# A change to a kernel

A Trainium2 kernel in raw Bass. Each change is traced through the code before it is run; then its result is given, and at the end why.

## The inputs

From the reference program:

~~~python
D_MODEL = 2048
BATCH = 1
SEQ = 128
DEPTH = 1
DEC_BATCH = 1
DEC_SEQ = 512
PAST_LEN = 128
GRID_W = 64
MIX_WIDTH = D_MODEL
GLA_WIDTH = MIX_WIDTH // 2
POOL_WIDTH = MIX_WIDTH - GLA_WIDTH
GLA_HEADS = 4
GLA_DV = GLA_WIDTH // GLA_HEADS
GLA_DK = GLA_DV // 2
GLA_KEY_WIDTH = GLA_HEADS * GLA_DK
GLA_GATE_RANK = 16
GLA_GATE_TEMP = 16.0
GLA_CHUNK = 64
POOL_WINDOWS = (2, 4, 8, 16)
POOL_GROUPS = len(POOL_WINDOWS)
POOL_GROUP_DIM = POOL_WIDTH // POOL_GROUPS
D_FF = ((8 * D_MODEL + 2) // 3 + 255) // 256 * 256
ALPHA = (2 * DEPTH) ** 0.25
BETA = (8 * DEPTH) ** -0.25
LN_EPS = 1e-5
Q_OFF = 0
K_OFF = Q_OFF + GLA_KEY_WIDTH
V_OFF = K_OFF + GLA_KEY_WIDTH
G_OFF = V_OFF + GLA_WIDTH
AF_OFF = G_OFF + GLA_WIDTH
AB_OFF = AF_OFF + GLA_GATE_RANK
P_OFF = AB_OFF + GLA_GATE_RANK
IN_WIDTH = P_OFF + POOL_WIDTH
kernel_name = 'hymba_gla_pool_dit_step'
_drawn_inputs = setup_inputs
def setup_inputs(seed: int = 0) -> dict:
    key = jax.random.key(seed)
    ks = jax.random.split(key, 22)
    nrm = lambda k, shape, s: jax.random.normal(k, shape, jnp.float32) * s
    return {
        'x_prompt': nrm(ks[0], (BATCH, SEQ, D_MODEL), 1.0),
        'x_sample': nrm(ks[1], (DEC_BATCH, DEC_SEQ, D_MODEL), 1.0),
        'state_gla': nrm(ks[2], (DEPTH, 2, DEC_BATCH, GLA_HEADS, GLA_DK, GLA_DV), 0.5),
        'c': nrm(ks[3], (DEC_BATCH, D_MODEL), 1.0),
        'c_ctx': nrm(ks[4], (D_MODEL,), 1.0),
        'ln_in_g': 1.0 + nrm(ks[5], (D_MODEL,), 0.05),
        'ln_in_b': nrm(ks[6], (D_MODEL,), 0.02),
        'w_ada': nrm(ks[7], (DEPTH, D_MODEL, 6 * D_MODEL), 0.5 * D_MODEL ** -0.5),
        'b_ada': nrm(ks[8], (DEPTH, 6 * D_MODEL), 0.02),
        'w_in': nrm(ks[9], (DEPTH, D_MODEL, IN_WIDTH), D_MODEL ** -0.5),
        'w_a2': nrm(ks[10], (DEPTH, 2, GLA_GATE_RANK, GLA_KEY_WIDTH), GLA_GATE_RANK ** -0.5),
        'b_a': nrm(ks[11], (DEPTH, 2, GLA_KEY_WIDTH), 0.5),
        'gla_norm_g': 1.0 + nrm(ks[12], (DEPTH, GLA_WIDTH), 0.05),
        'w_pool': nrm(ks[13], (DEPTH, POOL_GROUPS, POOL_GROUP_DIM, POOL_GROUP_DIM), POOL_GROUP_DIM ** -0.5),
        'pool_scale': 1.0 + nrm(ks[14], (DEPTH, POOL_WIDTH), 0.1),
        'w_out': nrm(ks[15], (DEPTH, MIX_WIDTH, D_MODEL), BETA * MIX_WIDTH ** -0.5),
        'ln1_g': 1.0 + nrm(ks[16], (DEPTH, D_MODEL), 0.05),
        'ln1_b': nrm(ks[17], (DEPTH, D_MODEL), 0.02),
        'w_gu': nrm(ks[18], (DEPTH, D_MODEL, 2 * D_FF), D_MODEL ** -0.5),
        'w_down': nrm(ks[19], (DEPTH, D_FF, D_MODEL), BETA * D_FF ** -0.5),
        'ln2_g': 1.0 + nrm(ks[20], (DEPTH, D_MODEL), 0.05),
        'ln2_b': nrm(ks[21], (DEPTH, D_MODEL), 0.02),
    }
def setup_inputs(seed=0):
    import zlib
    import numpy as np
    out = dict(_drawn_inputs(seed))
    spreads = {}
    factors = {'state_gla': 8.0,
     'gla_norm_g': 21.546,
     'pool_scale': 5.799,
     'ln1_b': 2.814,
     'ln2_b': 2.772}
    for name, (base, spread) in spreads.items():
        noise = np.random.default_rng([zlib.crc32(name.encode()), seed]).standard_normal(out[name].shape)
        drawn = base * np.exp(spread * noise) if base else spread * noise
        out[name] = __import__('jax').numpy.asarray(drawn.astype(out[name].dtype))
    for name, factor in factors.items():
        out[name] = (out[name] * factor).astype(out[name].dtype)
    return out
~~~

## The kernel

This version passes the check below. Parts that the changes do not touch are left out, as marked.

~~~python
import numpy as np
import concourse.bass as bass
from concourse import mybir
F32 = mybir.dt.float32
F32R = mybir.dt.float32r
U32 = mybir.dt.uint32
ALU = mybir.AluOpType
ACT = mybir.ActivationFunctionType
P = 128
D = 2048
KT = D // P
N_PROMPT, N_SAMPLE = 128, 512
T = N_PROMPT + N_SAMPLE
TT = T // P
HALF = T // 2
GRID_W = 64
ROWS = N_SAMPLE // GRID_W
HEADS, DK, DV = 4, 128, 256
# ... lines 19 to 25 left out
GROUPW = 256
D_FF = 5632
FB = D_FF // P
ALPHA = 2.0 ** 0.25
# ... lines 30 to 36 stand in the diff
def unit_plan():
    plan = [("a", 0, 0, A_OFF)]
    def head(h):
        return [("q", h, 0, h * DK), ("k", h, 0, KEYW + h * DK),
                ("v", h, 0, V_OFF + h * DV), ("v", h, 1, V_OFF + h * DV + P)]
    def gate(h):
        return [("g", h, 0, G_OFF + h * DV), ("g", h, 1, G_OFF + h * DV + P)]
    plan += head(0)
    for h in range(1, HEADS):
        plan += gate(h - 1) + head(h)
    plan += [("p", j // 2, j % 2, P_OFF + j * P) for j in range(8)]
    plan += gate(HEADS - 1)
    return plan
PLAN = unit_plan()
assert len(PLAN) == N_IN
KG_ORDER = (2, 3, 0, 1)
C_IDENT, C_TRI, C_ONES, C_IND = 0, 128, 384, 512
C_EPS = 516
# ... lines 55 to 67 left out
L_QE, L_KE, L_ST, L_O, L_AT, L_WA = 4480, 5120, 5760, 8320, 9600, 10240
L_PA, L_PB, L_PC, L_POOLED, L_RC, L_WP, L_STAGE = 10496, 11280, 11920, 12560, 13840, 14480, 14992
PAD = 8
PROW = GRID_W + 2 * PAD
# ... lines 72 to 78 stand in the diff
N_DG = FB // DG
HK = KT // 2
VER = HK * HALF
QUAD = HK * P
B11, B21, B22, T2, T3, T4, T1, B12 = range(8)
X_SLOT = {B21: 0, B22: 2, T2: 1, T3: 3}
SLOT_AFTER = (B21, T2, B22, T3)
PLAIN = 2
N_PLAIN, ITEMS = 8 * PLAIN, 6 * PLAIN
N_PROD = N_PLAIN + 7 * (FB - PLAIN)
N_ITEM = N_PROD - N_PLAIN + ITEMS
A11, A12, A21, A22, S1 = range(5)
W_OF = (A11, A12, A12, A11, A21, A22, S1)
# ... lines 92 to 98 stand in the diff
    if a < HK:
        return HK + (a - 4 if engine == "v" else a), 0
    return (a - HK if engine == "v" else a), 1
def prod_of(n):
    return PLAIN + (n - N_PLAIN) // 7, (n - N_PLAIN) % 7
LOW = 16384
PRO_ROW, PRO_TMP = 0, 1024
H_RING, H_ROW = 0, 2048
# ... lines 107 to 109 left out
STEP = 2048
SECTIONS = ((1, SC), (0, SH))
FIRST_STEPS = 32
RING = 3
# ... lines 114 to 119 left out
def make_schedule():
    steps = []
    for n, (kind, h, j, _) in enumerate(PLAN):
# ... lines 123 to 127 left out
    where = {(k, h, j): n for n, (k, h, j, _) in enumerate(PLAN)}
# ... lines 129 to 179 left out
    for kind, a, b, _ in SCHEDULE:
# ... lines 181 to 186 left out
STAGE_AT = {key: i for i, key in enumerate(STAGE)}
# ... lines 188 to 200 left out
def backbone(nc, x_all, state_gla, w_ada, w_in_b, wa2, w_pool_l, w_out, w_gu_b, w_down, consts,
             vecs, rcnt, rows, y_all, new_state):
    xn_d = nc.dram_tensor("normed_scratch", (TT, P, D), F32, kind="Internal").ap()
# ... lines 204 to 210 left out
    w_out_v = w_out.rearrange("(kg k p) (nb c) -> nb kg p k c", kg=4, k=4, p=P, nb=4)
# ... lines 212 to 216 left out
    x_hi = nc.alloc_sbuf_tensor("x_hi", [P, KT, T], F32R)
    x_lo = nc.alloc_sbuf_tensor("x_lo", [P, KT, T], F32R)
    raw_w = nc.alloc_sbuf_tensor("raw_w", [P, 2, UNIT], F32)
    w_hi = nc.alloc_sbuf_tensor("w_hi", [P, 2, UNIT], F32R)
    w_lo = nc.alloc_sbuf_tensor("w_lo", [P, 2, UNIT], F32R)
# ... lines 222 to 224 left out
    high = nc.alloc_sbuf_tensor("high", [P, HIGH], F32)
    ps = nc.alloc_psum_tensor("ps", [P, 8, 512], F32)
# ... lines 227 to 229 left out
    def cols(c, n):
        return perm[:, c:c + n]
    def lo(c, n):
        return low[:, c:c + n]
# ... lines 234 to 237 left out
    def tiles(ap, w=P):
# ... lines 239 to 249 left out
    def mv(t, i, n=1):
        return cols(C_MV + 4 * t + i, n)
# ... lines 252 to 259 left out
        src = high[:, H_RING:H_RING + STEP] if i % RING == 0 else lo(L_PA + (i % RING - 1) * STEP, STEP)
# ... lines 261 to 263 left out
    u_acc = lo(W_U, 10240).rearrange("p (t c) -> p t c", t=TT)
# ... lines 265 to 279 left out
    def whole(v, part):
        if v == B11:
            return low_r[:, X_FIRST + VER * part:X_FIRST + VER * part + VER]
        if v in X_SLOT:
            return x_flat[part][:, VER * X_SLOT[v]:VER * X_SLOT[v] + VER]
        if v == B12:
            return u_half[:, 0, HK * (1 - part):HK * (1 - part) + HK]
        return u_half[:, part, HK * (v - T4):HK * (v - T4) + HK]
# ... lines 288 to 292 left out
    def by_token(ap):
        return ap.rearrange("p (k t c) -> p k t c", k=HK, t=TT)
    h11, h12, h21, h22 = high[:, 0:VER], raw_version(T2, 0), raw_version(T3, 0), raw_version(B22)
# ... lines 296 to 328 left out
    split_done = sem("split_done")
    unit_used = sem("unit_used")
# ... lines 331 to 364 left out
    mix_split = sem("mix_split")
    u_in = [sem("u_in0"), sem("u_in1")]
    res_gain = sem("res_gain")
    gate_in = [sem("gate_in0"), sem("gate_in1")]
    out_filled = sem("out_filled")
    out_evac = sem("out_evac")
    ln1_moments = sem("ln1_moments")
    ln1_rstd = sem("ln1_rstd")
    scaled = sem("scaled")
    ln1_scale = sem("ln1_scale")
    ln1_normed = sem("ln1_normed")
    xn_out = sem("xn_out")
    turned_v = sem("turned_v")
    turned_s = sem("turned_s")
# ... lines 379 to 416 left out
    OUT_ACC = TT * 4
    FU = N_IN + N_OUT
    def hid_slot(x, j):
        return x[:, DG * (j % 4):DG * (j % 4) + DG, :]
    def hid_raw(j):
# ... lines 422 to 427 stand in the diff
        sp.dma_start(vec(0, N_VEC), vecs).then_inc(consts_in, 16)
        def load_x(t):
            if t >= 3:
                sp.wait_ge(turned, 4 * (t - 2))
# ... lines 432 to 441 left out
        def load_unit(u, src):
            if u >= 2:
                sp.wait_ge(split_done, u - 1)
            sp.dma_start(raw_w[:, u % 2, :], src).then_inc(raw_in[u % 2], 16)
# ... lines 446 to 451 left out
        load_unit(0, w_in_b[0])
# ... lines 453 to 505 left out
        def load_mix(i):
            kt = KG_ORDER[i // 4] * 4 + i % 4
            base = W_MIX + (i % 2) * 2 * T
            if i >= 2:
                sp.wait_ge(mix_split, i - 1)
            key = ("g", kt // 2, kt % 2) if kt < 8 else ("y", kt // 2 - 4, kt % 2)
            at = STAGE_AT[key]
            sp.wait_ge(spilled[at % 2], 16 * spills_before(at + 1, at % 2))
            if kt < 8:
                sp.wait_ge(o_out, 16 * (kt // 2 + 1))
            sp.dma_start(lo(base, T), mix_d[kt]).then_inc(mix_in[i % 2], 16)
# ... lines 517 to 531 stand in the diff
        for x, k in USES["poolmm", 3, 0]:
            sp.wait_ge(filled[x], k + 1)
        load_mix(0)
        load_mix(1)
# ... lines 536 to 542 stand in the diff
                    sp.wait_ge(drained[x], FILLS[x])
                sp.wait_ge(o_out, 16 * HEADS)
                sp.wait_ge(row_out, 16 * 8)
                sp.wait_ge(state_out, 16 * 2 * HEADS)
            if i in (3, 4):
                for t in range(2 * i - 6, 3 * i - 7):
                    sp.dma_start(u_acc[:, t, :], x_t[t]).then_inc(u_in[i - 3], 16)
            if i == 4:
                load_gates(0)
            if i == 5:
                sp.wait_ge(mix_split, KT)
            if i in (5, 7, 11):
                load_gates((i + 1) // 4 if i > 5 else 1)
        def load_quad(i, q):
            b = (0, 1, 0)[i] if i < 3 else i - 1
            unit, half = 2 * b + q // 2, q % 2
            if i == 0:
                sp.wait_ge(split_done, FU - 1 if q >= A21 else FU)
            elif i < 4:
                sp.wait_ge(prod_split, 4 * (i - 1) + (1, 3, 2, 4)[q])
            else:
                sp.wait_ge(prod_split, ITEMS + 7 * (b - 1 - PLAIN) + (4, 3, 5, 6)[q])
# ... lines 565 to 576 stand in the diff
                load_quad(i, q)
        def load_hid(j):
            if j < 2:
                sp.wait_ge(prod_done, N_PROD - 7 + B11 + 1)
# ... lines 581 to 587 left out
        def load_down(j):
            if j < 2:
                sp.wait_ge(prod_split, N_ITEM - 7 + (4 if j == 0 else 6))
            else:
                sp.wait_ge(split_done, FU + j - 1)
# ... lines 593 to 596 left out
        def load_down_rows(nb):
            if nb == 0:
# ... lines 599 to 601 left out
                sp.wait_ge(xn_out, 16 * TT)
# ... lines 603 to 605 left out
            sp.dma_start(u_acc[:, :, c], xn_d.rearrange("t p c -> p t c")[:, :, c]).then_inc(xn_in, 16)
# ... lines 607 to 635 left out
        for i in range(2):
            sp.wait_ge(split_done, FU + 4 * N_DG - 1 + i)
            sp.dma_start(raw_w[:, i, :], rows[4 + i:5 + i, :].to_broadcast([P, D])).then_inc(tail_rows_in, 16)
        for t in range(TT):
            sp.wait_ge(y_done, t + 1)
            sp.dma_start(y_t[t], u_acc[:, t, :]).then_inc(y_out, 16)
        sp.wait_ge(y_out, 16 * TT)
    @block.gpsimd
    def _(pool):
        nc.gpsimd.memset(cols(C_COND, 32 * KT), 0.0).then_inc(cond_zero, 1)
# ... lines 646 to 649 left out
        for b in range(PLAIN, FB):
# ... lines 651 to 654 left out
            nc.gpsimd.tensor_tensor(quad(S1), quad(A21), quad(A22), ALU.add).then_inc(s1_formed, 1)
# ... lines 656 to 670 left out
    def _(act):
        steps = [0]
        def link(ins):
            steps[0] += 1
            ins.then_inc(act_step, 1)
            act.wait_ge(act_step, steps[0])
        def split_in(u):
            s = u % 2
            act.wait_ge(raw_in[s], 16 * (u // 2 + 1))
            if u >= 2:
                act.wait_ge(unit_used, u - 1)
            nc.scalar.activation(w_hi[:, s, :], raw_w[:, s, :], ACT.Copy).then_inc(w_hi_done, 1)
# ... lines 683 to 691 left out
        def normalise(t, tile, moments_done, n):
            act.wait_ge(moments_done, n)
            deviation(t)
            nc.scalar.activation(tile, tile, ACT.Identity, bias=mv(t, 3),
                                 scale=mv(t, 2)).then_inc(normed, 1)
# ... lines 697 to 708 left out
        for q in range(4):
            first_row(2 * q)
            first_row(2 * q + 1)
            for k in range(4 * q, 4 * q + 4):
# ... lines 713 to 717 left out
                nc.scalar.activation(tmp[:, 0:N_PROMPT], xT[:, k, 0:N_PROMPT], ACT.Identity,
                                     bias=fold[:, SH, k, 0:1], scale=fold[:, SC, k, 0:1])
                nc.scalar.activation(tmp[:, N_PROMPT:T], xT[:, k, N_PROMPT:T], ACT.Identity,
                                     bias=fold[:, SH, k, 1:2], scale=fold[:, SC, k, 1:2]).then_inc(h_tmp, 1)
# ... lines 722 to 736 left out
        def evac(n):
            kind, h, j, _ = PLAN[n]
# ... lines 739 to 746 left out
            elif kind in "qk":
# ... lines 748 to 751 left out
                for half in range(2):
                    ins = nc.scalar.activation(half_of(dst, half), zin(n, half), ACT.Copy,
                                               scale=DK ** -0.5 if kind == "q" else 1.0)
# ... lines 755 to 783 left out
        for kind, a, b, uses in SCHEDULE:
# ... lines 785 to 788 left out
            elif kind == "vT":
# ... lines 790 to 794 left out
                nc.scalar.activation(tiles(lo(L_V, TT * DV), DV)[:, :, b * P:(b + 1) * P],
                                     tiles(pair(x)), ACT.Copy).then_inc(drained[x], 1)
            elif kind == "gate":
# ... lines 798 to 803 left out
                nc.scalar.activation(e, e, ACT.Ln, bias=1.0).then_inc(softplus, 1)
            elif kind == "cum":
# ... lines 806 to 811 left out
                nc.scalar.activation(lo(L_E, T), pair(x), ACT.Exp,
                                     scale=-1.0).then_inc(drained[x], 1)
# ... lines 814 to 821 left out
            elif kind == "norm":
                x, k = uses[0]
                act.wait_ge(filled[x], k + 1)
                nc.scalar.activation(lo(L_LA, T), pair(x), ACT.Ln, scale=1.0 / DV,
                                     bias=cols(C_EPS, 1)).then_inc(drained[x], 1)
                act.wait_ge(drained[x], k + 1)
                nc.scalar.activation(lo(L_LA, T), lo(L_LA, T), ACT.Exp, scale=-0.5).then_inc(rms_done, 1)
            elif kind == "poolmm":
                for blk, (x, k) in enumerate(uses):
                    i = STAGE_AT["y", a, blk]
                    stage_free(i)
                    act.wait_ge(filled[x], k + 1)
                    nc.scalar.activation(stage_slot(i), pair(x), ACT.Copy,
                                         scale=vec(V_PSC + 2 * a + blk, 1)).then_inc(drained[x], 1)
                    act.wait_ge(drained[x], k + 1)
                    act.dma_start(mix_d[8 + 2 * a + blk], stage_slot(i)).then_inc(spilled[i % 2], 16)
            elif kind == "adarow":
# ... lines 839 to 845 left out
                nc.scalar.activation(high[:, H_ROW:H_ROW + 512], ps[:, 3, :], ACT.Copy).then_inc(ada_row, 1)
# ... lines 847 to 851 left out
        split_in(N_IN + 2)
        split_in(N_IN + 3)
        for t in range(TT):
# ... lines 855 to 862 stand in the diff
                act.wait_ge(unit_used, FU - 1 if w < 2 else FU)
            else:
                act.wait_ge(prod_done, w - 3 if w < 8 else w + 1)
            if w < ITEMS:
                act.wait_ge(quad_in[PLAIN_Q[w % 4]], 16 * (w // 4 + 1))
            elif i < 2:
                act.wait_ge(quad_in[i], 16 * (b + 2))
            elif i == 2:
                act.wait_ge(s4_formed, b - PLAIN + 1)
            elif i == 3:
                act.wait_ge(s2_formed, b - PLAIN + 1)
            elif i == 4:
                act.wait_ge(s3_formed, b - PLAIN + 1)
            elif i == 5:
                act.wait_ge(quad_in[A22], 16 * (b + 2))
            else:
                act.wait_ge(s1_formed, b - PLAIN + 1)
            src = quad(PLAIN_Q[w % 4] if w < ITEMS else W_OF[i])
            nc.scalar.activation(weight(0, w), src, ACT.Copy).then_inc(prod_hi, 1)
        def round_version(out, src):
            nc.scalar.activation(out, src, ACT.Copy).then_inc(ver_hi, 1)
# ... lines 884 to 890 stand in the diff
                nc.scalar.activation(dst[:, at:at + P], src[:, 0:P], ACT.Identity, bias=fold[:, SH, kt, 0:1],
                                     scale=fold[:, SC, kt, 0:1])
            skip = P if half == 0 else 0
            nc.scalar.activation(dst[:, at + skip:at + HALF], src[:, skip:HALF], ACT.Identity,
                                 bias=fold[:, SH, kt, 1:2], scale=fold[:, SC, kt, 1:2]).then_inc(folded_s, 1)
        def silu_plain(g):
            act.wait_ge(prod_done, 4 * g + 3)
            if g >= 2:
                act.wait_ge(gated, g - 1)
# ... lines 900 to 936 stand in the diff
        act.wait_ge(t_formed, 1)
        silu_plain(0)
        prod_round(7)
        act.wait_ge(t_formed, 3)
        act.wait_ge(ver_split, 5)
        round_version(whole(T2, 0), raw_version(T2))
        act.wait_ge(t_formed, 4)
        round_version(whole(T3, 0), raw_version(T3))
        silu_plain(1)
# ... lines 946 to 948 left out
        def hid_round(j):
# ... lines 950 to 954 left out
            nc.scalar.activation(hid_slot(x_hi, j), hid_raw(j), ACT.Copy).then_inc(hid_hi, 1)
        def down_round(j):
# ... lines 957 to 961 left out
            nc.scalar.activation(w_hi[:, j % 2, :], raw_w[:, j % 2, :], ACT.Copy).then_inc(down_hi, 1)
        for n in range(9, N_PROD):
            b, i = prod_of(n)
            if n > N_PLAIN and i == 1:
# ... lines 966 to 968 left out
            if n - 1 < N_ITEM:
                prod_round(n - 1)
# ... lines 971 to 991 left out
        for t in range(TT):
            act.wait_ge(moments, TT + t + 1)
            nc.scalar.activation(mv(t, 2), mv(t, 1), ACT.Sqrt, bias=cols(C_EPS, 1)).then_inc(scaled, 1)
    @block.vector
    def _(dve):
        steps = [0]
        def link(ins):
            steps[0] += 1
            ins.then_inc(dve_step, 1)
            dve.wait_ge(dve_step, steps[0])
        def split_rest(u):
            s = u % 2
            dve.wait_ge(w_hi_done, u + 1)
            nc.vector.tensor_tensor(w_lo[:, s, :], raw_w[:, s, :], w_hi[:, s, :].bitcast(F32),
                                    ALU.subtract).then_inc(split_done, 1)
        def stats(tile, at, blocks):
            for i in blocks:
                ins = nc.vector.bn_stats(at[:, 6 * i:6 * i + 6], tile[:, 512 * i:512 * i + 512])
            return ins
        def evac_turned(t):
            for b in range(4):
                i = 4 * t + b
                dve.wait_ge(turned, i + 1)
                nc.vector.tensor_copy(xT[:, 4 * b:4 * b + 4, t * P:(t + 1) * P],
                                      tiles(ps[:, 4 + b % 2, :])).then_inc(turned_out, 1)
        def affine(t, tile, gain, shift, done, n):
            dve.wait_ge(normed, n)
            link(nc.vector.tensor_tensor(tile, tile, gain, ALU.mult))
            nc.vector.tensor_tensor(tile, tile, shift, ALU.add).then_inc(done, 1)
        def ln_in(t):
            dve.wait_ge(x_in[t % 3], 16 * (t // 3 + 1))
            link(stats(lo(S_X + (t % 3) * D, D), cols(C_STAT + 24 * (t % 2), 24), range(4)))
            nc.vector.bn_aggr(mv(TT + t, 0, 2), cols(C_STAT + 24 * (t % 2), 24)).then_inc(moments, 1)
        def add_bias(i, q, dst, src, done):
            bias = b_ada_col[:, i, 4 * q:4 * q + 4].unsqueeze(2).to_broadcast([P, 4, 2])
# ... lines 1027 to 1065 left out
        def pool_tile(grp, j):
# ... lines 1067 to 1076 left out
            src, n, s, dst = lo(pa, PPR), PPR, 1, pb
            while s < w:
                n -= s
                link(nc.vector.tensor_tensor(lo(dst, n), src[:, 0:n], src[:, s:s + n], ALU.add))
                src, dst, s = lo(dst, n), (pc if dst == pb else pb), 2 * s
# ... lines 1082 to 1087 left out
            src, n, s, dst = grid, PROW, 1, pb
            while s < w:
# ... lines 1090 to 1092 left out
                src, dst, s = nxt, (pc if dst == pb else pb), 2 * s
# ... lines 1094 to 1112 left out
        for kind, a, b, uses in SCHEDULE:
# ... lines 1114 to 1134 left out
            elif kind == "cum":
# ... lines 1136 to 1148 left out
                nc.vector.tensor_tensor(lo(L_KE, T), lo(L_K, T), lo(L_E, T), ALU.mult).then_inc(ke_done, 1)
            elif kind == "score":
# ... lines 1151 to 1155 left out
                nc.vector.copy_predicated(tiles(lo(L_E3, T)), mask, tiles(pair(xa))).then_inc(drained[xa], 1)
# ... lines 1157 to 1184 left out
            elif kind == "mix":
                for dv, (x, k) in enumerate(uses):
# ... lines 1187 to 1192 left out
                    else:
                        xx, kk = USES["mix", a, 0][dv]
                        dve.wait_ge(drained[xx], kk + 1)
                        nc.vector.tensor_tensor(o, o, pair(x), ALU.add).then_inc(drained[x], 1)
            elif kind == "norm":
                dve.wait_ge(rms_done, a + 1)
                for dv in range(2):
                    o = lo(L_O + dv * T, T)
                    nc.vector.scalar_tensor_tensor(o, o, vec(V_NORM + 2 * a + dv, 1), lo(L_LA, T),
                                                   ALU.mult, ALU.mult).then_inc(o_normed, 1)
# ... lines 1203 to 1208 left out
        for i in range(KT):
            kt = KG_ORDER[i // 4] * 4 + i % 4
            if i == KT - 4:
                dve.wait_ge(unit_used, N_IN)
            elif i % 4 == 0:
                dve.wait_ge(last_part, i // 4 + 1)
            base = W_MIX + (i % 2) * 2 * T
            n_in[i % 2] += 32 if kt < 8 else 16
            dve.wait_ge(mix_in[i % 2], n_in[i % 2])
            if kt < 8:
                link(nc.vector.tensor_tensor(lo(base, T), lo(base, T), lo(base + T, T), ALU.mult))
            split_tile(lo(base, T), kt, mix_split)
            if i in (5, 9, 13):
                split_rest(N_IN + 1 + (i - 5) // 4)
        def prod_rest(n):
            dve.wait_ge(prod_hi, n + 1)
            src = quad(PLAIN_Q[n % 4] if n < ITEMS else W_OF[(n - ITEMS) % 7])
            nc.vector.tensor_tensor(weight(1, n), src, weight(0, n).bitcast(F32),
                                    ALU.subtract).then_inc(prod_split, 1)
        xa, ka = USES["adacol", 11, 0][0]
# ... lines 1229 to 1277 stand in the diff
            src = ps[:, TURN_V[a % 2], 0:HALF]
            dst = (h11, h21, h12)[a // 4 if a < HK else 2]
            at = HALF * (kt % HK)
            if half == 0:
                nc.vector.tensor_scalar(dst[:, at:at + P], src[:, 0:P], fold[:, SC, kt, 0:1],
                                        fold[:, SH, kt, 0:1], ALU.mult, ALU.add)
            skip = P if half == 0 else 0
            nc.vector.tensor_scalar(dst[:, at + skip:at + HALF], src[:, skip:HALF], fold[:, SC, kt, 1:2],
                                    fold[:, SH, kt, 1:2], ALU.mult, ALU.add).then_inc(folded_v, 1)
        def version_rest(out, src, hi, n):
            if n:
                dve.wait_ge(ver_hi, n)
            nc.vector.tensor_tensor(out, src, hi.bitcast(F32), ALU.subtract).then_inc(ver_split, 1)
        def difference(out, a, b):
            nc.vector.tensor_tensor(out, a, b, ALU.subtract).then_inc(t_formed, 1)
        def hidden_plain(g):
            dve.wait_ge(silu_done, g + 1)
            dve.wait_ge(prod_done, 4 * g + 4)
            nc.vector.tensor_tensor(hid_half(PLAIN_PAIR[g], PLAIN_HALF[g]), post_b if g % 2 else sil,
# ... lines 1297 to 1326 stand in the diff
        difference(by_token(raw_version(T2)), by_token(h22), raw_version(T1))
        prod_rest(6)
        version_rest(whole(B12, 1), by_token(h12), whole(B12, 0), 4)
        prod_rest(7)
        dve.wait_ge(t_formed, 3)
        version_rest(whole(B22, 1), h22, whole(B22, 0), 5)
        difference(raw_version(T4), by_token(raw_version(T2)), by_token(h21))
        hidden_plain(0)
        hidden_plain(1)
        dve.wait_ge(t_formed, 4)
        version_rest(whole(T2, 1), raw_version(T2), whole(T2, 0), 6)
        version_rest(whole(T3, 1), raw_version(T3), whole(T3, 0), 7)
        def hid_rest(j):
            dve.wait_ge(hid_hi, j + 1)
            nc.vector.tensor_tensor(hid_slot(x_lo, j), hid_raw(j), hid_slot(x_hi, j).bitcast(F32),
                                    ALU.subtract).then_inc(hid_split, 1)
        def finish(b):
            dve.wait_ge(silu_done, 2 * b + 2)
            dve.wait_ge(posted, 4 * (b - PLAIN) + 4)
            nc.vector.tensor_tensor(hid_half(b, 1), post_b, post_a(b), ALU.mult).then_inc(gated, 1)
        def post(m):
# ... lines 1348 to 1357 left out
            if i == 1:
                dve.wait_ge(first_copy, n + 1)
                dve.wait_ge(gated, 2 * b - 1)
                nc.vector.tensor_tensor(sil, prod_bank(m), a, ALU.add).then_inc(gate_sum, 1)
            elif i == 3:
# ... lines 1363 to 1365 left out
                nc.vector.tensor_tensor(post_b, prod_bank(m - 1), a, ALU.add).then_inc(posted, 1)
            elif i == 4:
                dve.wait_ge(posted, 4 * n + 1)
                nc.vector.tensor_tensor(a, prod_bank(m), a, ALU.add).then_inc(posted, 1)
            elif i == 5:
# ... lines 1371 to 1375 left out
                nc.vector.tensor_tensor(hid_half(b, 0), hid_half(b, 0), sil, ALU.mult).then_inc(gated, 1)
            else:
                dve.wait_ge(posted, 4 * n + 3)
                nc.vector.tensor_tensor(post_b, prod_bank(m), post_b, ALU.add).then_inc(gate_sum, 1)
                nc.vector.tensor_tensor(a, prod_bank(m), a, ALU.add).then_inc(posted, 1)
# ... lines 1381 to 1400 left out
        for nb in range(4):
            at = G_GATE
            for g in range(N_DG):
# ... lines 1404 to 1406 left out
                if g == 6:
                    dve.wait_ge(down_gates_in, 80 * (nb + 1))
                    for i in range(2):
                        row = high[:, at + 512 * i:at + 512 * i + 512]
                        nc.vector.tensor_tensor(row, row, high[:, G_BIAS:G_BIAS + 512],
                                                ALU.add).then_inc(down_gates, 1)
                    dve.wait_ge(down_gates, 2 * nb + 2)
                    dve.wait_ge(xn_in, 16 * (nb + 1))
                    for t in range(TT):
                        blk = u_acc[:, t, nb * 512:nb * 512 + 512]
                        nc.vector.tensor_tensor(blk, blk, high[:, G_LN:G_LN + 512],
                                                ALU.mult).then_inc(ln1_gained, 1)
                    for t in range(TT):
                        blk = u_acc[:, t, nb * 512:nb * 512 + 512]
# ... lines 1421 to 1423 left out
            for t in range(TT):
                i = TT * nb + t
                gate = high[:, at + (0 if t == 0 else 512):at + (0 if t == 0 else 512) + 512]
                blk = u_acc[:, t, nb * 512:nb * 512 + 512]
                acc = ps[:, (i + 7) % 8, :]
# ... lines 1429 to 1451 left out
    def _(pe):
        mm = nc.tensor.matmul
# ... lines 1454 to 1470 left out
        def main_part(n, b):
            part = KG_ORDER[b] if n == N_IN - 1 else b
            for half in range(2):
                for k in range(4 * part, 4 * part + 4):
# ... lines 1475 to 1478 left out
                    xh = x_hi[:, k, half * HALF:(half + 1) * HALF]
                    xl = x_lo[:, k, half * HALF:(half + 1) * HALF]
# ... lines 1481 to 1538 left out
        for kind, a, b, uses in SCHEDULE:
# ... lines 1540 to 1553 left out
            elif kind == "vT":
# ... lines 1555 to 1558 left out
                src = L_STAGE + (STAGE_AT["v", a, b] % 2) * T
# ... lines 1560 to 1633 left out
            elif kind == "poolmm":
                pe.wait_ge(pooled, 2 * a + 2)
                pe.wait_ge(pool_in, 32 * (a + 1))
                for blk, (x, k) in enumerate(uses):
                    take(x, k)
                    for c, n in ((0, 512), (512, T - 512)):
                        for c2 in range(2):
                            ins = pair_mm(x, n, c, lo(L_WP + c2 * 256 + blk * P, P),
                                          lo(L_POOLED + c2 * T + c, n), c2 == 0, c2 == 1)
                    ins.then_inc(filled[x], 1)
            elif kind == "adasum":
# ... lines 1645 to 1647 left out
                mm(pair(x, 512)[0:2, :], group_sum, high[:, H_ROW:H_ROW + 512],
                   start=True, stop=True).then_inc(filled[x], 1)
            elif kind == "adacol":
# ... lines 1651 to 1653 left out
                for kk in range(4):
                    ins = mm(pair(x, 8)[:, 2 * kk:2 * kk + 2], high[:, H_ROW + kk * P:H_ROW + (kk + 1) * P],
                             group_sum, start=True, stop=True)
                ins.then_inc(filled[x], 1)
# ... lines 1658 to 1688 stand in the diff
            if half == 0:
                for t in range(2):
                    nc.tensor.transpose(out[:, t * P:t * P + P], u_acc[:, t, c:c + P], ident)
                ins = nc.tensor.transpose(out[:, 2 * P:HALF], u_acc[0:64, 2, c:c + P], ident[0:64, 0:64])
            else:
                nc.tensor.transpose(out[:, 0:64], u_acc[64:P, 2, c:c + P], ident[64:P, 64:P])
                for t in range(3, TT):
                    at = 64 + (t - 3) * P
                    ins = nc.tensor.transpose(out[:, at:at + P], u_acc[:, t, c:c + P], ident)
            return ins
        def turn_v(a):
            if a >= 2:
                pe.wait_ge(folded_v, a - 1)
            turn_half(TURN_V[a % 2], *turned_of("v", a)).then_inc(turned_v, 1)
        def turn_s(a):
# ... lines 1704 to 1713 stand in the diff
                wh = weight(0, w)[:, k * P:(k + 1) * P]
                wl = weight(1, w)[:, k * P:(k + 1) * P]
                mm(out, wh, version(v, 0, k), start=first and k == 0, stop=False)
                mm(out, wh, version(v, 1, k), start=False, stop=False)
                ins = mm(out, wl, version(v, 0, k), start=False, stop=last and k == HK - 1)
            ins.then_inc(prod_done, 1)
        def plain(n):
            g, i = divmod(n, 4)
            w = n if n < HK else n - 4
            pe.wait_ge(prod_split, w + 1)
            if n == HK:
                pe.wait_ge(folded_s, 2 * HK)
            if n == 12:
# ... lines 1727 to 1749 stand in the diff
                pe.wait_ge(gated, (n - N_PLAIN) // 2 + 1)
                return
            b, i = prod_of(n - 8)
            if i == 0:
# ... lines 1754 to 1758 left out
        for n in range(N_PLAIN, N_PROD):
# ... lines 1760 to 1762 left out
        for nb in range(4):
            for g in range(N_DG):
                j = N_DG * nb + g
                s = j % 2
                pe.wait_ge(split_done, FU + j + 1)
# ... lines 1768 to 1772 left out
                for t in range(TT):
# ... lines 1774 to 1776 left out
                    for k in range(DG):
                        rh = w_hi[:, s, k * 512:(k + 1) * 512]
                        rl = w_lo[:, s, k * 512:(k + 1) * 512]
                        xh = hid_slot(x_hi, j)[:, k, t * P:(t + 1) * P]
                        xl = hid_slot(x_lo, j)[:, k, t * P:(t + 1) * P]
                        begin, end = g == 0 and k == 0, g == N_DG - 1 and k == DG - 1
# ... lines 1783 to 1857 left out
~~~

## The check

Each version is built for the chip and then run in the instruction-level simulator with its race detector on. The run must end, and the outputs must be finite and agree with the reference within bounds. A version can fail by a data race, a semaphore race, a deadlock, NaN or inf, wrong values, a read of memory that it has not written, or a refusal by the build. The simulator fills memory that was never written with NaN and refuses most reads of bytes that still belong to an earlier tile.

## Change 1, to the kernel above

~~~diff
--- before.py
+++ after.py
@@ -30,7 +30,7 @@
 EPS = 1e-5
 UNIT = 2048
 N_IN = 33
-N_OUT = 16
+N_OUT = 20
 SC, SH = 0, 1
 V_OFF, G_OFF, A_OFF, P_OFF = 1024, 2048, 3072, 3104
 K_ARR = 2 * RANK + 1
@@ -72,7 +72,7 @@
 PPR = N_PROMPT + 2 * PAD
 S_XT, S_X = 0, 10240
 W_U, W_MIX = 0, 10240
-W_GATE = (12800, 10240)
+W_ROWS = (12800, 10240)
 X_FIRST, S_TMP = 10240, 15360
 D_RAW = 10240
 DG = 4
@@ -92,7 +92,14 @@
 PLAIN_Q = (A11, A21, A12, A22)
 PLAIN_PAIR, PLAIN_HALF = (0, 1, 1, 0), (0, 0, 1, 1)
 PLAIN_BANK = ((1, 2), (3, 4), (5, 6), (7, 0))
-TURN_V, TURN_S = (0, 6), (7, 5)
+TURN_V, TURN_S = (0, 6), (7, 3, 7, 5)
+SPLIT = 3
+def out_unit(i):
+    if i < 12:
+        return i // 4, i % 4, (0, TT)
+    return 3, i % 4, ((0, SPLIT) if i < 16 else (SPLIT, TT))
+def turn_bank_s(a):
+    return TURN_S[a % 2 + (0 if a < HK else 2)]
 def turned_of(engine, a):
     if a < 4:
         return (a if engine == "v" else 4 + a), 0
@@ -422,6 +429,10 @@
         return lo(D_RAW + DG * T * (j % 2), DG * T).rearrange("p (k c) -> p k c", k=DG)
     def scan_index(h, d):
         return 2 * h + d
+    def gate_row(nb, i):
+        return lo((S_TMP if nb == 3 else W_ROWS[nb % 2]) + 512 * i, 512)
+    def out_row(nb, i):
+        return lo(W_ROWS[nb % 2] + 1024 + 512 * i, 512)
     @block.sync
     def _(sp):
         sp.dma_start(perm[:, 0:C_VEC], consts).then_inc(consts_in, 16)
@@ -517,15 +528,14 @@
             if kt < 8:
                 sp.dma_start(lo(base + T, T), gs_d[kt]).then_inc(mix_in[i % 2], 16)
         def load_gates(nb):
-            base = W_GATE[nb % 2]
             if nb >= 2:
                 sp.wait_ge(out_evac, TT * (nb - 1))
             c = slice(nb * 512, nb * 512 + 512)
             for i in range(2):
-                sp.dma_start(lo(base + 512 * i, 512),
+                sp.dma_start(gate_row(nb, i),
                              mod_d[0, i:i + 1, c].to_broadcast([P, 512])).then_inc(gate_in[nb % 2], 16)
             for i, row in enumerate((6, 0, 1)):
-                sp.dma_start(lo(base + 1024 + 512 * i, 512),
+                sp.dma_start(out_row(nb, i),
                              rows[row:row + 1, c].to_broadcast([P, 512])).then_inc(gate_in[nb % 2], 16)
         n_out = spills_before(len(STAGE), 0), spills_before(len(STAGE), 1)
         sp.wait_ge(pooled, 8)
@@ -536,7 +546,8 @@
         for i in range(2, N_OUT):
             for m in range(4 * i - 6, min(4 * i - 2, KT)):
                 load_mix(m)
-            load_unit(N_IN + i, w_out_v[i // 4, KG_ORDER[i % 4]])
+            nb, kg, _ = out_unit(i)
+            load_unit(N_IN + i, w_out_v[nb, KG_ORDER[kg]])
             if i == 3:
                 for x in range(2):
                     sp.wait_ge(spilled[x], 16 * n_out[x])
@@ -565,12 +576,15 @@
             sp.dma_start(quad(q), w_gu_b[unit, :, QUAD * half:QUAD * half + QUAD]).then_inc(quad_in[q], 16)
         for q in PLAIN_Q:
             load_quad(0, q)
+        def store_normed(tiles):
+            for t in tiles:
+                sp.wait_ge(ln1_normed, t + 1)
+                sp.dma_start(xn_d[t], u_acc[:, t, :]).then_inc(xn_out, 16)
+        store_normed(range(SPLIT))
         load_quad(1, A11)
         load_quad(1, A21)
-        for t in range(TT):
-            sp.wait_ge(ln1_normed, t + 1)
-            sp.dma_start(xn_d[t], u_acc[:, t, :]).then_inc(xn_out, 16)
         load_quad(1, A12)
+        store_normed(range(SPLIT, TT))
         load_quad(1, A22)
         for i in (2, 3):
             for q in PLAIN_Q:
@@ -855,8 +869,15 @@
             act.wait_ge(u_in[0 if t < 2 else 1], 32 if t < 2 else 48)
             nc.scalar.activation(u_acc[:, t, :], u_acc[:, t, :], ACT.Identity, bias=mv(TT + t, 3),
                                  scale=mv(TT + t, 2)).then_inc(x_normed, 1)
-        for u in range(N_IN + 4, FU):
+        for u in range(N_IN + 4, N_IN + 17):
             split_in(u)
+        def ln1_root(t):
+            act.wait_ge(ln1_moments, t + 1)
+            nc.scalar.activation(mv(t, 2), mv(t, 1), ACT.Sqrt, bias=cols(C_EPS, 1)).then_inc(ln1_rstd, 1)
+        def ln1_normalise(t):
+            act.wait_ge(ln1_scale, t + 1)
+            nc.scalar.activation(u_acc[:, t, :], u_acc[:, t, :], ACT.Identity, bias=mv(t, 3),
+                                 scale=mv(t, 2)).then_inc(ln1_normed, 1)
         def prod_round(w):
             b, i = PLAIN + (w - ITEMS) // 7, (w - ITEMS) % 7
             if w < 4:
@@ -884,7 +905,7 @@
         def fold_s(a):
             kt, half = turned_of("s", a)
             act.wait_ge(turned_s, a + 1)
-            src = ps[:, TURN_S[a % 2], 0:HALF]
+            src = ps[:, turn_bank_s(a), 0:HALF]
             dst = (h11, h21, h22)[a // 4 if a < HK else 2]
             at = HALF * (kt % HK)
             if half == 0:
@@ -900,37 +921,44 @@
             out = post_b if g % 2 else sil
             nc.scalar.activation(out, ps[:, PLAIN_BANK[g][0], 0:HALF], ACT.Silu).then_inc(silu_done, 1)
         first, second = slice(0, VER // 2), slice(VER // 2, VER)
-        prod_round(0)
-        prod_round(1)
-        for t in range(TT):
-            act.wait_ge(ln1_moments, t + 1)
-            nc.scalar.activation(mv(t, 2), mv(t, 1), ACT.Sqrt, bias=cols(C_EPS, 1)).then_inc(ln1_rstd, 1)
-            act.wait_ge(ln1_scale, t + 1)
-            nc.scalar.activation(u_acc[:, t, :], u_acc[:, t, :], ACT.Identity, bias=mv(t, 3),
-                                 scale=mv(t, 2)).then_inc(ln1_normed, 1)
+        ln1_root(0)
+        ln1_normalise(0)
+        split_in(N_IN + 17)
+        ln1_root(1)
+        ln1_root(2)
+        ln1_normalise(1)
+        split_in(N_IN + 18)
+        ln1_normalise(2)
+        split_in(N_IN + 19)
         act.wait_ge(folded, 5)
         for a in range(4):
             fold_s(a)
         act.wait_ge(folded_s, 4)
-        act.wait_ge(out_evac, OUT_ACC)
+        act.wait_ge(out_evac, 3 * TT + SPLIT)
         round_version(whole(B11, 0)[:, second], h11[:, second])
+        prod_round(0)
+        prod_round(1)
         act.wait_ge(unit_used, FU)
         for a in range(4, HK):
             fold_s(a)
+        prod_round(2)
         act.wait_ge(folded_v, HK)
         round_version(whole(B21, 0)[:, first], h21[:, first])
         act.wait_ge(folded_s, HK)
         round_version(whole(B21, 0)[:, second], h21[:, second])
-        prod_round(2)
         prod_round(3)
+        ln1_root(3)
+        ln1_normalise(3)
+        ln1_root(4)
+        prod_round(4)
+        ln1_normalise(4)
+        prod_round(5)
         for a in range(HK, 2 * HK):
             fold_s(a)
         act.wait_ge(turned_v, 2 * HK)
         act.wait_ge(xn_out, 16 * TT)
         act.wait_ge(folded_v, 2 * HK)
         round_version(whole(B12, 0), by_token(h12))
-        prod_round(4)
-        prod_round(5)
         act.wait_ge(folded_s, 2 * HK)
         round_version(whole(B22, 0), h22)
         prod_round(6)
@@ -1229,49 +1257,55 @@
         dve.wait_ge(drained[xa], ka + 1)
         fold_norm(V_LN1, 0, KT)
         stat1 = cols(C_COND, 24 * TT).rearrange("p (t c) -> p t c", t=TT)
+        def evac_out(nb, t):
+            i = TT * nb + t
+            blk = u_acc[:, t, nb * 512:nb * 512 + 512]
+            acc = ps[:, i % 7, :]
+            if nb == 3 and t == SPLIT - 1:
+                dve.wait_ge(unit_used, N_IN + 16)
+            elif t == TT - 1:
+                dve.wait_ge(unit_used, N_IN + (N_OUT if nb == 3 else 4 * nb + 4))
+            else:
+                dve.wait_ge(out_filled, (TT - 1) * nb + t + (0 if nb == 3 and t >= SPLIT else 1))
+            link(nc.vector.tensor_tensor(acc, acc, gate_row(nb, 0 if t == 0 else 1), ALU.mult))
+            nc.vector.scalar_tensor_tensor(blk, blk, ALPHA, acc, ALU.mult, ALU.add).then_inc(out_evac, 1)
+            dve.wait_ge(out_evac, i + 1)
+            ins = stats(u_acc[:, t, :], stat1[:, t], [nb])
+            if nb == 3:
+                link(ins)
+                nc.vector.bn_aggr(mv(t, 0, 2), stat1[:, t]).then_inc(ln1_moments, 1)
+        def ln1_scales(t):
+            dve.wait_ge(ln1_rstd, t + 1)
+            link(nc.vector.reciprocal(mv(t, 2), mv(t, 2)))
+            nc.vector.scalar_tensor_tensor(mv(t, 3), mv(t, 0), -1.0, mv(t, 2), ALU.mult,
+                                           ALU.mult).then_inc(ln1_scale, 1)
         for nb in range(4):
-            base = W_GATE[nb % 2]
             dve.wait_ge(gate_in[nb % 2], 80 * (nb // 2 + 1))
             for i in range(2):
-                link(nc.vector.tensor_tensor(lo(base + 512 * i, 512), lo(base + 512 * i, 512),
-                                             lo(base + 1024, 512), ALU.add))
+                link(nc.vector.tensor_tensor(gate_row(nb, i), gate_row(nb, i), out_row(nb, 0), ALU.add))
             for t in range(TT):
                 blk = u_acc[:, t, nb * 512:nb * 512 + 512]
                 dve.wait_ge(x_normed, t + 1)
-                nc.vector.tensor_tensor(blk, blk, lo(base + 1536, 512), ALU.mult).then_inc(res_gain, 1)
+                nc.vector.tensor_tensor(blk, blk, out_row(nb, 1), ALU.mult).then_inc(res_gain, 1)
             for t in range(TT):
                 blk = u_acc[:, t, nb * 512:nb * 512 + 512]
                 dve.wait_ge(res_gain, TT * nb + t + 1)
-                ins = nc.vector.tensor_tensor(blk, blk, lo(base + 2048, 512), ALU.add)
+                ins = nc.vector.tensor_tensor(blk, blk, out_row(nb, 2), ALU.add)
             link(ins)
             for kg in range(2 if nb == 0 else 0, 3):
-                if nb < 3 or kg < 2:
-                    split_rest(N_IN + 4 * nb + 2 + kg)
-            if nb == 3:
-                prod_rest(0)
-                prod_rest(1)
-            for t in range(TT):
-                i = TT * nb + t
-                gate = lo(base + (0 if t == 0 else 512), 512)
-                blk = u_acc[:, t, nb * 512:nb * 512 + 512]
-                acc = ps[:, i % 7, :]
-                if t < TT - 1:
-                    dve.wait_ge(out_filled, (TT - 1) * nb + t + 1)
-                else:
-                    dve.wait_ge(unit_used, N_IN + 4 * nb + 4)
-                link(nc.vector.tensor_tensor(acc, acc, gate, ALU.mult))
-                nc.vector.scalar_tensor_tensor(blk, blk, ALPHA, acc, ALU.mult, ALU.add).then_inc(out_evac, 1)
-                dve.wait_ge(out_evac, i + 1)
-                ins = stats(u_acc[:, t, :], stat1[:, t], [nb])
-                if nb == 3:
-                    link(ins)
-                    nc.vector.bn_aggr(mv(t, 0, 2), stat1[:, t]).then_inc(ln1_moments, 1)
-                    dve.wait_ge(ln1_rstd, t + 1)
-                    link(nc.vector.reciprocal(mv(t, 2), mv(t, 2)))
-                    nc.vector.scalar_tensor_tensor(mv(t, 3), mv(t, 0), -1.0, mv(t, 2), ALU.mult,
-                                                   ALU.mult).then_inc(ln1_scale, 1)
+                split_rest(N_IN + 4 * nb + 2 + kg)
             if nb < 3:
+                for t in range(TT):
+                    evac_out(nb, t)
                 split_rest(N_IN + 4 * nb + 5)
+        evac_out(3, 0)
+        ln1_scales(0)
+        evac_out(3, 1)
+        evac_out(3, 2)
+        ln1_scales(1)
+        split_rest(N_IN + 17)
+        ln1_scales(2)
+        split_rest(N_IN + 18)
         def fold_v(a):
             kt, half = turned_of("v", a)
             dve.wait_ge(turned_v, a + 1)
@@ -1297,30 +1331,37 @@
                                     ps[:, PLAIN_BANK[g][1], 0:HALF], ALU.mult).then_inc(gated, 1)
         dve.wait_ge(folded, 5)
         first, second = slice(0, VER // 2), slice(VER // 2, VER)
-        for a in range(4):
-            fold_v(a)
+        fold_v(0)
+        fold_v(1)
+        split_rest(N_IN + 19)
+        fold_v(2)
+        fold_v(3)
         dve.wait_ge(folded_v, 4)
-        dve.wait_ge(out_evac, OUT_ACC)
+        dve.wait_ge(out_evac, 3 * TT + SPLIT)
         link(nc.vector.tensor_copy(whole(B11, 0)[:, first], h11[:, first]))
         version_rest(whole(B11, 1)[:, first], h11[:, first], whole(B11, 0)[:, first], 0)
+        prod_rest(0)
+        version_rest(whole(B11, 1)[:, second], h11[:, second], whole(B11, 0)[:, second], 1)
+        prod_rest(1)
         dve.wait_ge(unit_used, FU)
-        fold_v(4)
-        fold_v(5)
-        version_rest(whole(B11, 1)[:, second], h11[:, second], whole(B11, 0)[:, second], 1)
-        fold_v(6)
-        fold_v(7)
+        for a in range(4, HK):
+            fold_v(a)
         version_rest(whole(B21, 1)[:, first], h21[:, first], whole(B21, 0)[:, first], 2)
+        prod_rest(2)
         version_rest(whole(B21, 1)[:, second], h21[:, second], whole(B21, 0)[:, second], 3)
-        prod_rest(2)
+        evac_out(3, 3)
         prod_rest(3)
+        ln1_scales(3)
+        evac_out(3, 4)
+        ln1_scales(4)
+        prod_rest(4)
+        prod_rest(5)
         for a in range(HK, 2 * HK):
             fold_v(a)
         dve.wait_ge(folded_v, 2 * HK)
         dve.wait_ge(turned_s, 2 * HK)
         dve.wait_ge(xn_out, 16 * TT)
         difference(raw_version(T1), by_token(h12), by_token(h11))
-        prod_rest(4)
-        prod_rest(5)
         dve.wait_ge(folded_s, 2 * HK)
         difference(raw_version(T3), h22, h12)
         dve.wait_ge(t_formed, 1)
@@ -1658,31 +1699,33 @@
         pe.wait_ge(zin_evac, N_IN)
         for x in range(2):
             pe.wait_ge(drained[x], FILLS[x])
-        for nb in range(4):
-            for kg in range(4):
-                u = N_IN + 4 * nb + kg
-                s = u % 2
-                pe.wait_ge(split_done, u + 1)
-                for t in range(TT):
-                    i = TT * nb + t
-                    if kg == 0 and i >= 7:
-                        pe.wait_ge(out_evac, i - 6)
-                    for k in range(4):
-                        kt = KG_ORDER[kg] * 4 + k
-                        if nb == 0:
-                            pe.wait_ge(mix_split, 4 * kg + k + 1)
-                        rh = w_hi[:, s, k * 512:(k + 1) * 512]
-                        rl = w_lo[:, s, k * 512:(k + 1) * 512]
-                        xh = x_hi[:, kt, t * P:(t + 1) * P]
-                        xl = x_lo[:, kt, t * P:(t + 1) * P]
-                        begin, end = kg == 0 and k == 0, kg == 3 and k == 3
-                        mm(ps[:, i % 7, :], xh, rh, start=begin, stop=False)
-                        mm(ps[:, i % 7, :], xh, rl, start=False, stop=False)
-                        ins = mm(ps[:, i % 7, :], xl, rh, start=False, stop=end)
-                    if kg == 3 and t < TT - 1:
-                        ins.then_inc(out_filled, 1)
-                    elif t == TT - 1:
-                        ins.then_inc(unit_used, 1)
+        def out_tile(i, t):
+            nb, kg, tokens = out_unit(i)
+            s = (N_IN + i) % 2
+            acc = ps[:, (TT * nb + t) % 7, :]
+            if t == tokens[0]:
+                pe.wait_ge(split_done, N_IN + i + 1)
+            if kg == 0 and TT * nb + t >= 7:
+                pe.wait_ge(out_evac, TT * nb + t - 6)
+            for k in range(4):
+                kt = KG_ORDER[kg] * 4 + k
+                if nb == 0:
+                    pe.wait_ge(mix_split, 4 * kg + k + 1)
+                rh = w_hi[:, s, k * 512:(k + 1) * 512]
+                rl = w_lo[:, s, k * 512:(k + 1) * 512]
+                xh = x_hi[:, kt, t * P:(t + 1) * P]
+                xl = x_lo[:, kt, t * P:(t + 1) * P]
+                begin, end = kg == 0 and k == 0, kg == 3 and k == 3
+                mm(acc, xh, rh, start=begin, stop=False)
+                mm(acc, xh, rl, start=False, stop=False)
+                ins = mm(acc, xl, rh, start=False, stop=end)
+            if t == tokens[1] - 1:
+                ins.then_inc(unit_used, 1)
+            elif kg == 3:
+                ins.then_inc(out_filled, 1)
+        for i in range(18):
+            for t in range(*out_unit(i)[2]):
+                out_tile(i, t)
         def turn_half(bank, kt, half):
             out = ps[:, bank, 0:HALF]
             c = kt * P
@@ -1704,10 +1747,13 @@
             if a >= 2:
                 pe.wait_ge(folded_s, a - 1)
             else:
-                pe.wait_ge(out_evac, OUT_ACC)
-            turn_half(TURN_S[a % 2], *turned_of("s", a)).then_inc(turned_s, 1)
+                pe.wait_ge(out_evac, 3 * TT + SPLIT)
+            turn_half(turn_bank_s(a), *turned_of("s", a)).then_inc(turned_s, 1)
         def product(out, w, v, n, first, last):
             for k in range(HK):
+                if (n, k) in TURN_AT:
+                    turn_v(TURN_AT[n, k])
+                    turn_s(TURN_AT[n, k])
                 if n < N_PLAIN + 7 and k % 4 == 0:
                     count = {B11: 1 + k // 4, B21: 3 + k // 4, B12: 5, B22: 6, T2: 7, T3: 8, T4: 9, T1: 10}[v]
                     pe.wait_ge(ver_split, count)
@@ -1727,23 +1773,22 @@
                 pe.wait_ge(folded_v, 2 * HK)
             v = (B11, B21)[i // 2] if PLAIN_HALF[g] == 0 else (B12, B22)[i // 2]
             product(ps[:, PLAIN_BANK[g][i % 2], 0:HALF], w, v, n, i < 2, i >= 2)
-        pe.wait_ge(ln1_normed, 3)
-        for a in (0, 2, 4):
-            turn_v(a)
-            turn_v(a + 1)
-            turn_s(a)
-            turn_s(a + 1)
-        plain(0)
-        turn_v(6)
-        turn_v(7)
-        turn_s(6)
-        turn_s(7)
-        plain(1)
-        pe.wait_ge(ln1_normed, TT)
-        for a in range(HK, 2 * HK):
-            turn_v(a)
-            turn_s(a)
-        for n in range(2, N_PLAIN):
+        TURN_AT = {(0, 1): 4, (0, 3): 5, (0, 5): 6, (0, 7): 7}
+        TURN_AT.update({(5 + i // 4, 2 * (i % 4)): HK + i for i in range(HK)})
+        pe.wait_ge(ln1_normed, SPLIT)
+        turn_v(0)
+        turn_s(0)
+        turn_v(1)
+        turn_s(1)
+        for t in range(SPLIT, TT):
+            out_tile(18, t)
+            turn_v(t - 1)
+            turn_s(t - 1)
+        for t in range(SPLIT, TT):
+            out_tile(19, t)
+        for n in range(N_PLAIN):
+            if n == 5:
+                pe.wait_ge(ln1_normed, TT)
             plain(n)
         def bank_free(n):
             if n < N_PLAIN + 8:
~~~

### Trace

1. The diff, in order.
   - `N_OUT` goes 16 to 20, so `FU` goes 49 to 53.
   - `W_GATE` becomes `W_ROWS`. `TURN_S` becomes (7, 3, 7, 5). `SPLIT`, `out_unit` and `turn_bank_s` are added.
   - `gate_row` and `out_row` are added, with gate rows of nb 3 at `S_TMP`. `load_gates` uses both.
   - SP: the `load_unit` source comes from `out_unit`. `store_normed` is split into tiles 0..2 and 3..4 around quad loads.
   - ACT: `split_in` to N_IN+16, then 17, 18, 19 between LN1 steps. Tiles 3 and 4 are normalised after `prod_round(3)`, and `prod_round(4)`, `(5)` move ahead of the second folds.
   - DVE: `evac_out` and `ln1_scales` are added. `prod_rest` and the folds are reordered.
   - PE: `out_tile` is added, with units 18 and 19 mixed with turns. `TURN_AT` issues turns inside `product`.

2. Units. `out_unit(12..15)` gives nb 3, kg 0..3, tokens 0..2, and 16..19 gives tokens 3..4. `(N_IN + i) % 2` matches slot `u % 2` in `split_in`. The last units are 51 (slot 1) and 52 (slot 0). Before the change they were 47 and 48, with the same parities. `load_quad(0, q)` waits `FU - 1` for A21 and A22 (upper half of `raw_w`) and `FU` for A11 and A12, so each waits for the right slot. `load_mix` is given an empty range for large i, since `min(4 * i - 2, KT)` is 16.

3. `split_rest` coverage. nb 0 gives N_IN+4 and 5. nb 1 gives 6, 7, 8, 9. nb 2 gives 10 to 13. nb 3 gives 14, 15, 16, then 17, 18, 19. None is missing or repeated.

4. `out_filled`. nb 0..2 give 12. Unit 15 raises it at t=0 and 1, to 14, and t=2 raises `unit_used`. Unit 19 raises it at t=3, to 15, and t=4 raises `unit_used` to 53. The waits are 13, 14, `N_IN + 16`, 12+3+0=15 and `N_IN + N_OUT`. All match.

5. PSUM banks of nb 3: i=15..19 gives banks 1, 2, 3, 4, 5. Could a turn strike an open accumulation in bank 4 or 5? Turns 0..7 use 0, 6, 7, 3. Bank 3 held token tile 2, and `pe.wait_ge(out_evac, 3 * TT + SPLIT)` waits for 18, its evacuation. Banks 0 and 6 held i=14 and i=13, drained earlier. `first_mm` clears bits only in its own bank, per the Trainium skill's PSUM page, so mixing turns into an accumulation in another bank does no harm. Plain products 0..3 use banks 1 and 2, 4..7 use 3 and 4. Bank 4 is read by `evac_out(3, 3)`, which precedes `prod_rest(4)` on DVE with its own completion wait, and `plain(4)` needs `prod_split` 5. Bank 5 for turn 9 is drained before `ln1_normed` reaches 5, awaited at n == 5. Closed.

6. SBUF rows. `gate_row(3, i)` covers 15360..16384, within `LOW`. `out_row(3, i)` covers 11264..14336 minus what i exceeds: for i=0..2 it is 11264..12800. B11 hi is 10240..12800 and B11 lo is 12800..15360, so the late gate multiply for tiles 3 and 4 reads outside both. Before, `L_STAGE` (14992..16272) reached into 15360. SP waits `spilled[x]` at i == 3, before `load_gates(3)` at i == 11. Closed for the printed users. The addresses of `raw_version` and `sil` are in lines left out.

   The first range named for `out_row` in this step was loose; 11264..12800 is the right one.

7. First waits across engines. DVE `evac_out(3, 0)` needs unit 15, whose split is already done. ACT `ln1_root(0)` then `ln1_normalise(0)` meets DVE `ln1_scales(0)`. `split_in(N_IN + 17)` needs `unit_used` N_IN+16, which is unit 15 finished. ACT roots 1 and 2 follow `evac_out(3, 1)` and `(3, 2)`, and DVE `ln1_scales(1)` follows. `split_rest(N_IN + 17)` frees PE unit 17, `split_in(N_IN + 19)` waits on unit 17, and DVE `split_rest(N_IN + 19)` comes after `fold_v(1)`, whose turn precedes `out_tile(18, 3)`. No cycle.

8. `TURN_AT` in `plain(0)`: turns 4..7 at k=1, 3, 5, 7. `turn_v(6)` needs `folded_v` 5, that is `fold_v(4)`. DVE gets there after `prod_rest(1)` and `unit_used` FU, both available before `plain(0)` ends. `version_rest` of B11's second half precedes it, which meets `ver_split` 2 at k=4. Closed.

9. Tiles 3 and 4. ACT `prod_round(3)`, `ln1_root(3)`, `ln1_normalise(3)`, `ln1_root(4)`, `prod_round(4)` (needs `prod_done` 1 and the second A11 quad, which SP loads before `store_normed(range(SPLIT, TT))`), `ln1_normalise(4)`, `prod_round(5)` (needs `prod_done` 2). DVE runs `evac_out(3, 3)`, `prod_rest(3)`, scales 3, `evac_out(3, 4)`, scales 4, `prod_rest(4)`, `prod_rest(5)`. PE passes `plain(0)` to `plain(4)` on `prod_split` up to 5. All are met.

10. The second set of turns: `TURN_AT.update({(5 + i // 4, 2 * (i % 4)): HK + i for i in range(HK)})`.
    - i=0..3 gives (5, 0), (5, 2), (5, 4), (5, 6) for turns 8..11.
    - i=4..7 gives (6, 0), (6, 2), (6, 4), (6, 6) for turns 12..15.

    In `plain(5)`, `prod_split` 6 is met by `prod_rest(5)`. Turns 8..11 are issued, `turn_v(10)` waits `folded_v` 9, and DVE is in `for a in range(HK, 2 * HK)`, so it is met. After `plain(5)`, `turned_v` and `turned_s` are both 12.

11. Can PE enter `plain(6)`? Its w is `n if n < HK`, so 6, and `pe.wait_ge(prod_split, w + 1)` waits for 7, before `product` and hence before turn 12. `prod_split` has had one increment from each of `prod_rest(0)` to `(5)`: it is 6. The next is `prod_rest(6)`. On DVE it stands after the loop `fold_v(8..15)`, `wait_ge(folded_v, 2 * HK)`, `wait_ge(turned_s, 2 * HK)` and two printed differences. `fold_v(12)` executes `dve.wait_ge(turned_v, a + 1)` for 13, and `turned_v` stands at 12.

    Might ACT release it? `prod_round(6)` also follows `fold_s(8..15)`, and `fold_s(12)` waits `turned_s` 13. No other increment of `prod_split` is printed, and the thresholds in `load_quad` (4 per plain quad round, `(1, 3, 2, 4)[q]`) agree with one per `prod_rest`.

    So PE waits for `prod_split` 7, DVE waits for `turned_v` 13 and ACT for `turned_s` 13. Each release stands behind another's wait. Before the change turns 8..15 were all issued before `plain(2)`, so this cycle is new.

12. Remaining places. Turns 12..15 would use banks 0, 6, 7, 5 against bank 3 of `plain(6)`, with no conflict. `plain(8)` in bank 5 waits `folded_s` 16. These are never reached.

13. Weighing. Counts, banks and the moved rows close as far as the printed lines show. The cycle in step 11 involves fixed program order and holds on every schedule. A race hidden in an unprinted address is only possible. The forecast is a deadlock, with PE at the start of `plain(6)`, and DVE and ACT at their thirteenth turned half.

Verdict before the run: it deadlocks (chance of passing: 3 in 100).

### Result

The version deadlocked.

~~~text
DeadlockException: Deadlock detected!
simulate(): machine quiescent with 13 timeline(s) still parked — deadlock:
  Core 0: DVE waits for PE, PE waits for DVE.
  Core 0: DVE is stuck at I-5610 (TensorScalarPtr, kernel.py:1319): turned_v (Sem185) is 12 and must be >= 13. PE I-13854 (Matmult, kernel.py:1740) would add 1, but comes 3 instructions after I-13851, where PE is stuck; 3 more instructions would add to it.
  Core 0: PE is stuck at I-13851 (EventSemaphore, just before kernel.py:1737): prod_split (Sem201) is 6 and must be >= 7. DVE I-5626 (TensorTensor, kernel.py:1254) would add 1, but comes 8 instructions after I-5610, where DVE is stuck; 299 more instructions would add to it.
  Core 0: PL is s
~~~

## Trying a fix

Step 11 found it: PE stands before `plain(6)` with `prod_split` 6 of 7, and DVE in a fold with `turned_v` 12 of 13. Turns 12 to 15 must be issued before that wait, so all eight belong in `plain(5)`, still inside `product`.

~~~diff
--- before.py
+++ after.py
@@ -1775,5 +1775,5 @@
             product(ps[:, PLAIN_BANK[g][i % 2], 0:HALF], w, v, n, i < 2, i >= 2)
         TURN_AT = {(0, 1): 4, (0, 3): 5, (0, 5): 6, (0, 7): 7}
-        TURN_AT.update({(5 + i // 4, 2 * (i % 4)): HK + i for i in range(HK)})
+        TURN_AT.update({(5, i): HK + i for i in range(HK)})
         pe.wait_ge(ln1_normed, SPLIT)
         turn_v(0)
~~~

`plain(5)` has eight values of k, so turns 8 to 15 all leave there, after `ln1_normed` 5. Their banks 0, 6, 7 and 5 avoid its bank 4, and each turn waits only for a fold two turns back. DVE and ACT then reach item 6. The stores awaited through `xn_out` need only `prod_split` 3 and the normalised tiles. The remaining risk is a race in unprinted addresses that the deadlock hid. Chance of passing: 85 in 100.

The patched version passed the check.

The pass confirms that the cycle is gone and that nothing behind it failed; the patched version was not run on a chip. The patch cures the fault, and gives up the turns spread into `plain(6)`. "Must be issued before that wait" is too strong: item 6 could instead be split on ACT and DVE ahead of fold 12, keeping turns 12 to 15 in `plain(6)`. That order follows from the printed waits only, and the body of `weight` is left out.

## Why change 1 failed

The deciding rule comes from the code: each engine meets its waits in program order, so an increment behind a blocked wait never fires. Before the change the turn loop stood ahead of `plain(2)`, so no fold waited for a turn that stood behind a product whose split came after that fold.

A chip would hang too: the waits cannot be satisfied, which the Trainium skill's page on debugging hangs lists as a kernel-level cause.

The trace in hindsight. The forecast was right. Step 11 decided it; step 10 supplied the count of 12.

Step 11 has one false count: "two printed differences". Three stand before `prod_rest(6)`: T1, T3 and T2. The cycle is unaffected.

Step 11's ACT wait at `turned_s` 13 follows from the printed code but is not in the visible part of the message, which gives waits only for DVE and PE.

The failing run got past steps 7 to 9 without a block: PE reached `plain(6)` and DVE reached `fold_v(12)`. Step 12 compared turns 12 to 15 with bank 3 of `plain(6)`; in the patched version they run inside `plain(5)`, whose bank is 4. Step 6 left the unprinted addresses of `raw_version` and `sil` open, and the pass of the patched version showed no fault there.

To carry over. When work is moved inside a later product on one engine, list the waits that product meets before reaching it, and check that the increments they need do not stand, on the other engines, behind waits for that same moved work.
